# A change to a kernel

A Trainium2 kernel in raw Bass. Each change is traced through the code before it is run; then its result is given, and at the end why.

## The inputs

From the reference program:

~~~python
D_MODEL = 1024
BATCH = 1
SEQ = 256
DEPTH = 2
GRID_W = 64
CTX_LEN = 256
EPS = 1e-6
ROPE_THETA = 10000.0
Q_BLOCK = 128
FOURIER_WIDTH = D_MODEL // 4
FOURIER_GROUPS = 4
FOURIER_GROUP_DIM = FOURIER_WIDTH // FOURIER_GROUPS
DIFF_WIDTH = D_MODEL - FOURIER_WIDTH
DIFF_HEAD_DIM = 64
DIFF_V_DIM = 2 * DIFF_HEAD_DIM
DIFF_HEADS = DIFF_WIDTH // DIFF_V_DIM
IN_WIDTH_EVEN = 3 * DIFF_WIDTH + FOURIER_WIDTH
ATTN_SCALE = DIFF_HEAD_DIM ** -0.5
LAMBDA_STD = 0.1
CONV_WIDTH = 31
D_FF = -(-8 * D_MODEL // (3 * 256)) * 256
N_A_LAYERS = DEPTH // 2
N_B_LAYERS = DEPTH - N_A_LAYERS
D_RNN = D_MODEL
RG_HEADS = 4
RG_BLOCK = D_RNN // RG_HEADS
CONV_W = 4
RG_C = 8.0
HEAD_DIM = 128
N_HEADS = D_MODEL // HEAD_DIM
D_ATT = N_HEADS * HEAD_DIM
MOBA_BLOCK = 256
MOBA_TOPK = 3
Q_CHUNK = 16
NEG_INF = -1e30
_drawn_inputs = setup_inputs
def setup_inputs(seed=0):
    out = dict(first_inputs(seed))
    for name, value in second_inputs(seed + 1).items():
        if name != "x":
            out[name + "_2"] = value
    return out
def setup_inputs(seed=0):
    import zlib
    import numpy as np
    out = dict(_drawn_inputs(seed))
    spreads = {}
    factors = {'ev_lambda_q2': 8.0,
     'od_pw1_b': 8.0,
     'od_dw_b': 6.042,
     'od_ln_g': 3.55,
     'od_ln_b': 7.726,
     'od_pw2_b': 5.187,
     'norm_g_2': 5.685,
     'rg_conv_b_2': 7.574,
     'rg_b_a_2': 8.0,
     'rg_b_x_2': 8.0,
     'kv_norm_g_2': 8.0,
     'kv_mod_b_2': 8.0,
     'final_norm_g_2': 2.795}
    for name, (base, spread) in spreads.items():
        noise = np.random.default_rng([zlib.crc32(name.encode()), seed]).standard_normal(out[name].shape)
        drawn = base * np.exp(spread * noise) if base else spread * noise
        out[name] = jnp.asarray(drawn.astype(out[name].dtype))
    for name, factor in factors.items():
        out[name] = (out[name] * factor).astype(out[name].dtype)
    return out
~~~

## The kernel

This version passes the check below. Parts that the changes do not touch are left out, as marked.

~~~python
from contextlib import ExitStack
import concourse.bass as bass
from concourse import mybir
F32 = mybir.dt.float32
R32 = mybir.dt.float32r
BF16 = mybir.dt.bfloat16
ALU = mybir.AluOpType
ACT = mybir.ActivationFunctionType
AX_X = mybir.AxisListType.X
P = 128
D = 1024
KT = D // P
S = 256
# ... lines 14 to 19 left out
SUB_SCALE = 1.0 - 0.2
# ... lines 21 to 23 left out
RG_CONV = 4
# ... lines 25 to 30 left out
ADA0 = 8
# ... lines 32 to 53 left out
COL = {}
# ... lines 55 to 57 left out
        COL[_name] = _g * P + _r
# ... lines 59 to 86 left out
def build(nc, t_in, out):
    with ExitStack() as ctx:
        sems = {}
        def sem(name):
            if name not in sems:
                sems[name] = ctx.enter_context(nc.semaphore(name))
            return sems[name]
# ... lines 94 to 96 left out
        def place(name, shape, offset, dtype=F32):
            return nc.alloc_sbuf_tensor_at(name, shape, dtype, offset=ARENA + offset)
        KB = 1024
# ... lines 100 to 104 left out
        BIG = 116 * KB
# ... lines 106 to 109 left out
        xn = place("xn", [P, NT, D], S1)
# ... lines 111 to 121 left out
        ident = small("ident", [P, P])
        ones = small("ones", [P, P])
        pcol = small("pcol", [P, 5 * P])
        mcol = small("mcol", [P, 20 * KT])
        mcol_ctx = small("mcol_ctx", [P, 2 * KT])
        silu_c = small("silu_c", [P, 3, KT])
        four_g = small("four_g", [P, 2, 2, P])
        rope = small("rope", [P, NT, 2, 32])
# ... lines 130 to 136 left out
        lam_tmp = small("lam_tmp", [P, 8])
        mx = small("mx", [P, 2, 2])
        nb = small("nb", [P, 2, 2])
        esum = small("esum", [P, 2, 2])
        rsum = small("rsum", [P, 2, 2])
        sp_c = small("sp_c", [P, 8, KT])
# ... lines 143 to 149 stand in the diff
        ctxT_hi = place("ctxT_hi", [P, KT, S], BIG + 32 * KB, R32)
        ctxT_lo = place("ctxT_lo", [P, KT, S], BIG + 40 * KB, R32)
        qT = place("qT", [P, HEADS, S], BIG)
        kT = place("kT", [P, HEADS, KEYS], BIG + 6 * KB)
        v_tok = place("v_tok", [P, 4, DIFF_W], BIG + 18 * KB)
        f_tok = place("f_tok", [P, NT, S], BIG + 30 * KB)
        rope_cos = place("rope_cos", [P, 512], 196 * KB)
        rope_sin = place("rope_sin", [P, 512], 198 * KB)
        rot = place("rot", [P, 2, 512], S1)
# ... lines 159 to 184 left out
        RUP = S + RG_CONV - 1
# ... lines 186 to 206 left out
        bank = [ctx.enter_context(nc.psum_tensor(f"bank{i}", [P, 512], F32)) for i in range(8)]
# ... lines 208 to 214 left out
        def pc(name, k=0, n=1):
            return pcol[:, COL[name] + k:COL[name] + k + n]
# ... lines 217 to 220 left out
        def _(sp):
            def load_unit(u, parts, i=None):
                n = u + ADA0
                if n >= N_LAND:
                    if n - N_LAND < ADA0:
                        sp.wait_ge(sem("ada0_used"), n - N_LAND + 1)
                    else:
                        sp.wait_ge(s_lo, at(n - N_LAND - ADA0 + 1, i, 6))
                slot = n % N_LAND
                for view, src in parts(w_land[slot]):
                    sp.dma_start(view, src).then_inc(landed[slot], 16)
# ... lines 232 to 237 left out
            def cols_pair(wa, ca, wb, cb, j):
                def parts(land):
                    v = land[:, :].rearrange("p (k n) -> p k n", k=4)
                    return [(v[:, :, 256 * h:256 * h + 256], kview(w)[:, 4 * j:4 * j + 4, bass.ds(c, 256)])
                            for h, (w, c) in enumerate(((wa, ca), (wb, cb)))]
# ... lines 243 to 248 left out
            ada = t_in["ada_w"]
            w_in = t_in["ev_w_in"][0]
            def rows(name, src, n, g, r):
                sp.dma_start(prow[r:r + n, g, :], src).then_inc(sem(f"prow{g}"), 16)
            def as_rows(name):
                h = t_in[name]
# ... lines 255 to 259 left out
            def load_rows(g):
                r = 0
                for name, n in ROW_GROUPS[g]:
                    if name == "od_dw_w_a":
                        src = as_rows("od_dw_w")[0:n, :]
                    elif name == "od_dw_w_b":
                        src = as_rows("od_dw_w")[P:P + n, :]
                    elif name in ("mod_b_2_0", "mod_b_2_1"):
                        layer = int(name[-1])
                        src = as_rows("mod_b_2")[n * layer:n * layer + n, :]
                    else:
                        src = as_rows(name)
                    rows(name, src, n, g, r)
# ... lines 273 to 289 stand in the diff
                       lambda j: cols_half(w_in, 768, j), lambda j: cols_half(w_in, 1280, j),
                       lambda j: cols_half(w_in, 1792, j)]
            for c in range(5):
# ... lines 293 to 298 stand in the diff
                    for g in range(4):
                        r = 64 * (g % 2)
                        sp.dma_start(four_w[r:r + 64, g // 2, r:r + 64], t_in["ev_fourier_w"][0, g]).then_inc(sem("four_in"), 16)
            def load_dense(stage, w, n_cols):
                for c in range(n_cols // 512):
                    for j in range(2):
                        load_unit(BASE[stage] + 2 * c + j, cols_half(w, 512 * c, j))
            def load_ffn(layer, loops):
                w1, w3, w2 = (t_in[n][layer] for n in ("ffn_w1", "ffn_w3", "ffn_w2"))
# ... lines 308 to 311 left out
                for n in loops:
                    with sp.Fori(0, n) as i:
# ... lines 314 to 321 left out
            load_dense("out", t_in["ev_w_out"][0], D)
# ... lines 323 to 327 left out
            load_pairs("pw1", t_in["od_pw1_w"][0])
            load_dense("pw2", t_in["od_pw2_w"][0], D)
            load_ffn(1, (5,))
            load_dense("rg_in", t_in["rg_w_in_2"][0], 2 * D)
            load_dense("rg_out", t_in["rg_w_out_2"][0], D)
            load_dense("kv", t_in["w_kv_2"], 2 * D)
            load_dense("att_in", t_in["att_w_in_2"][0], 2 * D)
            load_dense("att_out", t_in["att_w_out_2"][0], D)
            for t in range(NT):
                sp.wait_ge(sem("result"), t + 1)
                sp.dma_start(out[0, t * P:(t + 1) * P, :], xn[:, t, :]).then_inc(sem("stored"), 16)
# ... lines 339 to 344 stand in the diff
            pool.wait_ge(sem("ones"), 2)
            def pow_half(stage, n):
                pool.wait_ge(*seen("ms", stage, 1))
                pool.tensor_tensor(rstd[:, 0:n], ms[:, 0:n], neg_half[:, 0:n], ALU.pow).then_inc(sem("rstd"), 1)
            def pow_tiles(stage):
# ... lines 350 to 359 left out
            ada = [t_in["ada_w"][n] for n in range(2)]
            mod = [t_in["mod_w_2"][n] for n in range(2)]
            pow_half("n_x", NT)
            pow_half("n_ctx", NT)
            for q in range(3):
                load_job(q, ada[0], (q + 2) * D, range(2))
                if q == 2:
                    pool.wait_ge(sem("rot"), 16)
                    pool.dma_start(dft[:, :, :], t_in["k_dft"].rearrange("(t p) n -> p t n", p=P)).then_inc(sem("dft_in"), 16)
                load_job(q, ada[0], (q + 2) * D, range(2, 4))
            load_job(3, ada[0], 5 * D, range(2))
            pool.wait_ge(sem("rot"), 16)
            pool.dma_start(mask[:, :], t_in["k_mask"]).then_inc(sem("mask_in"), 16)
# ... lines 373 to 389 left out
            for n in range(2 * NT):
                t, cols = n // 2, slice(512 * (n % 2), 512 * (n % 2) + 512)
                pool.tensor_tensor(x[:, t, cols], x[:, t, cols], bias_gate[:, cols], ALU.add).then_inc(sem("x_bias"), 1)
# ... lines 393 to 406 left out
            for n, name in enumerate(("rg_w_a_2", "rg_w_x_2")):
                pool.wait_ge(s_step, 8 * 16 - 2 + 2 * n)
                pool.dma_start(rg_w[n][:, :, :, :], t_in[name][0].rearrange("h (k p) j -> p h k j", p=P)).then_inc(sem(f"rg_w{n}"), 16)
# ... lines 410 to 422 left out
        def _(act):
            def split_hi(u, i=None):
                if u >= UNITS:
                    return
                n = u + ADA0
# ... lines 428 to 430 left out
                act.activation(w_hi[u % N_SPLIT][:, :], w_land[n % N_LAND][:, :], ACT.Copy).then_inc(s_hi, 1)
            def norm_square(stage, src, junk):
                for t in range(NT):
                    act.activation(junk[:, t, :], src[:, t, :], ACT.Square,
# ... lines 435 to 443 left out
            def full_hi(stage, full, hi, ks=range(KT)):
                for n, k in enumerate(ks):
                    act.wait_ge(*seen("full", stage, n + 1))
                    act.activation(hi[:, k, :], full[:, k, :], ACT.Copy).then_inc(sem("hi"), 1)
            def tile_hi(stage, full, hi, unit, residual_steps=None):
                for n in range(NT * KT):
# ... lines 450 to 455 left out
                    act.activation(hi[:, k, t * P:t * P + P], full[:, k, t * P:t * P + P], ACT.Copy).then_inc(sem("hi"), 1)
            def gate_copy(stage, dst=None, b=4):
                dst = gate if dst is None else dst
                act.wait_ge(*seen("gmm", stage, 1))
                for h in range(2):
                    act.activation(dst[:, 512 * h:512 * h + 512], bank[b + h][:, :], ACT.Copy).then_inc(sem("gate"), 1)
# ... lines 462 to 478 stand in the diff
                n = turned[0]
                turned[0] += 1
                act.wait_ge(sem("turn"), n + 1)
                act.activation(dst[:, h0:h0 + nh, tok:tok + P],
                               bank[(4, 6)[n % 2]][:, 0:nh * P].rearrange("p (h s) -> p h s", h=nh),
                               ACT.Copy).then_inc(sem("turn_out"), 1)
            def turns(c):
                if c in (0, 1):
                    for t in range(NT):
                        turn_copy(qT, 4 * c, 4 - 2 * c, t * P)
                if c in (2, 3):
                    for src in range(2):
# ... lines 491 to 496 stand in the diff
                    act.wait_ge(*seen("rstd", "n_x", 1))
                    norm_square("n_ctx", ctx_x, ctx_junk)
                if c == 1:
                    act.wait_ge(sem("four_gmm"), 1)
                    act.activation(four_g[:, :, :, :].rearrange("p c f n -> p (c f n)"), bank[2][:, :], ACT.Copy).then_inc(sem("four_gs"), 1)
# ... lines 502 to 510 left out
                if c == 2:
                    act.wait_ge(s_used, 6)
                    for t in range(NT):
                        act.activation(k_ctx[:, t, :], bank[2 + t][:, :], ACT.Copy).then_inc(sem("in_act"), 1)
                if c == 3:
                    act.wait_ge(s_used, 8)
                    act.wait_ge(sem("turn"), 8)
                    for t in range(NT):
                        act.activation(k_ctx[:, t, 0:256], bank[2 + t][:, 0:256], ACT.Copy).then_inc(sem("in_act"), 1)
                        act.activation(v_tok[:, t, 0:256], bank[2 + t][:, 256:512], ACT.Copy).then_inc(sem("in_act"), 1)
                if c == 4:
                    for src, tile in ((0, NT), (1, 0)):
                        act.wait_ge(*((sem("in_lat"), 3) if src == 0 else (s_used, 10)))
                        for t in range(NT):
                            act.activation(v_tok[:, tile + t, 256:768], bank[2 * src + t][:, :], ACT.Copy).then_inc(sem("in_act"), 1)
            for f in range(2):
                act.wait_ge(sem("four_ft"), f + 1)
                act.activation(ftT[:, f, :], bank[4 + f][:, :], ACT.Copy).then_inc(sem("four_fts"), 1)
            ITS = [(h, t) for h in range(HEADS) for t in range(NT)]
            def exps(n):
                for c in range(2):
# ... lines 532 to 534 left out
                    act.activation(prob[:, n % 2, c, :], bank[2 * (n % 2) + c][:, :], ACT.Exp, scale=0.125,
                                   bias=nb[:, n % 2, c:c + 1], accum_out=esum[:, n % 2, c:c + 1]).then_inc(sem("d_exp"), 1)
            def head_out(n):
                h, t = ITS[n]
                act.wait_ge(sem("d_pv"), n + 1)
                act.activation(o_tok[:, t, h * P:h * P + P], bank[6 + n % 2][:, 0:P], ACT.Copy,
                               scale=rsum[:, n % 2, 0:1]).then_inc(sem("d_o"), 1)
            exps(0)
            act.wait_ge(sem("four_y"), 1)
            for f in range(2):
                act.activation(xT_hi[:, HEADS + f, :], bank[6][:, 256 * f:256 * f + 256], ACT.Copy).then_inc(sem("four_hi"), 1)
            for n in range(len(ITS)):
# ... lines 547 to 551 left out
                act.activation(diffT[:, n % 2, :, :].rearrange("p k s -> p (k s)"), bank[4 + n % 2][:, :], ACT.Copy).then_inc(sem("d_diffT"), 1)
# ... lines 553 to 570 left out
            def ffn(layer, loops):
# ... lines 572 to 574 left out
                def silu(c, u, i=None):
                    act.wait_ge(s_used, at(u + 2, i, 6))
                    for t in range(NT):
                        act.activation(silu_g[:, t, :], bank[t][:, 0:256], ACT.Silu).then_inc(sem("silu_g"), 1)
                def hidden_hi(c, i=None):
                    act.wait_ge(sem("h_turn"), at(off + c + 1, i, 2))
                    act.activation(hT_hi[:, :, :].rearrange("p k s -> p (k s)"), bank[6][:, :], ACT.Copy).then_inc(sem("hT_hi"), 1)
# ... lines 582 to 604 left out
            def rows_out(stage, dst, chunks):
                for c in chunks:
# ... lines 607 to 612 left out
                    for t in range(NT):
                        act.activation(dst[:, t, :], bank[2 * (c % 2) + t][:, :], ACT.Copy).then_inc(sem(f"{stage}_tok"), 1)
                    yield c
            tile_hi("n_pw1", xfull, xT_hi, BASE["pw1"] + 2, 4)
            for c in rows_out("pw1", ag_tok, range(4)):
# ... lines 618 to 620 left out
                for e in range(2):
                    act.activation(sig[:, e, :], bank[5][:, 256 * e:256 * e + 256], ACT.Sigmoid,
                                   bias=pc("od_pw1_b", KT + 2 * c + e)).then_inc(sem("pw1_sig"), 1)
                if c >= 1:
                    act.wait_ge(sem("conv_pe"), c)
                for e in range(2):
                    for n in range(PE_TAPS):
                        w = COL["od_dw_w_a"] + (CONV - PE_TAPS + n) * KT + 2 * c + e
                        act.activation(tap_diag[e][:, n, :], ident[:, :], ACT.Copy, scale=pcol[:, w:w + 1]).then_inc(sem("tap_diag"), 1)
# ... lines 630 to 632 left out
            for k in range(KT):
                act.wait_ge(sem("ln_norm"), k + 1)
                act.activation(xfull[:, k, :], csq[:, k, :], ACT.Silu, scale=pc("od_ln_g", k),
                               bias=pc("od_ln_b", k)).then_inc(sem("full"), 1)
                act.wait_ge(*seen("full", "ln", k + 1))
                act.activation(xT_hi[:, k, :], xfull[:, k, :], ACT.Copy).then_inc(sem("hi"), 1)
# ... lines 639 to 649 left out
            def rg_rows(c):
# ... lines 651 to 653 left out
                for t in range(NT):
                    act.activation(rg_tok[:, t, :], bank[2 * (c % 2) + t][:, :], ACT.Copy).then_inc(sem("rg_in_tok"), 1)
            def rg_turned(c, func=ACT.Copy):
                act.wait_ge(sem("rg_in_turn"), c + 1)
                for g in range(2):
                    k = 4 * (c % 2) + 2 * g
                    dst = ru_pad[:, k:k + 2, RG_CONV - 1:RUP] if c < 2 else gT[:, k:k + 2, :]
                    act.activation(dst, bank[4 + g][:, :].rearrange("p (k s) -> p k s", k=2), func).then_inc(sem("rg_turned"), 1)
            def rg_sigmoids(g):
                n, h = RG_GROUPS[g]
                act.wait_ge(sem("rg_gates"), g + 1)
                for e in range(2):
                    k = 2 * h + e
                    dst, b = ((r_gate, "rg_b_a_2"), (i_gate, "rg_b_x_2"))[n]
                    act.activation(dst[:, k, :], bank[6 + g % 2][:, 256 * e:256 * e + 256], ACT.Sigmoid,
                                   bias=pc(b, k)).then_inc(sem("rg_sig"), 1)
                if n == 0:
                    act.wait_ge(sem("rg_conv"), RG_CONV * 4 * (h // 2 + 1))
                    for k in (2 * h, 2 * h + 1):
                        act.wait_ge(sem("rg_sig"), rg_sigs(0, k))
                        act.activation(b_seq[:, k, :], r_gate[:, k, :], ACT.Tanh, scale=sp_c[:, 7, k:k + 1]).then_inc(sem("rg_th"), 1)
# ... lines 675 to 702 left out
            for k in range(0, 4, 2):
                act.activation(gT[:, k:k + 2, :], gT[:, k:k + 2, :], ACT.Silu).then_inc(sem("rg_g"), 1)
# ... lines 705 to 709 left out
            def copies(stage, c, dst):
# ... lines 711 to 714 left out
                for t in range(NT):
                    if c < 2:
                        if c == 1:
                            act.wait_ge(sem(f"{stage}_turn"), t + 1)
                        act.activation(a_tok[:, t, :], bank[2 * (c % 2) + t][:, :], ACT.Copy).then_inc(sem(f"{stage}_tok"), 1)
# ... lines 720 to 723 left out
            for stage, dst, turned_dst in (("kv", av, akT), ("att_in", ag, aqT)):
                if stage == "att_in":
                    full_hi("n_att", kv_full, xT_hi)
                for c in range(4 if stage == "kv" else 2):
                    copies(stage, c, dst)
                    if c < 2:
                        for t in range(NT):
                            n = 2 * c + t
                            act.wait_ge(sem(f"{stage}_turn"), n + 1)
                            act.activation(turned_dst[:, 4 * c:4 * c + 4, t * P:t * P + P],
                                           bank[4 + n % 2][:, :].rearrange("p (h s) -> p h s", h=4),
                                           ACT.Copy).then_inc(sem(f"{stage}_turned"), 1)
# ... lines 736 to 745 left out
            def gate_rows(c):
                act.wait_ge(s_used, base + 2 * c + 2)
                for t in range(NT):
                    act.activation(ag[:, t, 512 * (c - 2):512 * (c - 2) + 512], bank[t][:, :], ACT.Copy).then_inc(sem("att_in_rows"), 1)
            split_hi(base + 6)
            a_exp(0)
            for n, (h, t) in enumerate(A_ITS):
# ... lines 753 to 757 left out
                act.activation(apT[:, n % 2, 0:t + 1, :].rearrange("p k s -> p (k s)"),
                               bank[4 + n % 2][:, 0:(t + 1) * P], ACT.Copy).then_inc(sem("a_apT"), 1)
# ... lines 760 to 770 left out
            for c in range(2):
                for t in range(NT):
                    part = ag[:, t, 512 * c:512 * c + 512]
                    act.activation(part, part, ACT.Silu).then_inc(sem("ag_silu"), 1)
            for k in range(KT):
                act.wait_ge(*seen("tr", "ao", 4 * (k // 2) + 4))
                act.activation(xT_hi[:, k, :], bank[4 + k // 2][:, 256 * (k % 2):256 * (k % 2) + 256], ACT.Copy).then_inc(sem("hi"), 1)
# ... lines 778 to 780 left out
        def _(dve):
            count = [0]
            def link(ins):
                count[0] += 1
                ins.then_inc(sem("dve_chain"), 1)
                dve.wait_ge(sem("dve_chain"), count[0])
            def split_lo(u, i=None):
# ... lines 788 to 791 left out
                dve.tensor_tensor(w_lo[u % N_SPLIT][:, :], w_land[n % N_LAND][:, :],
                                  w_hi[u % N_SPLIT][:, :].bitcast(F32), ALU.subtract).then_inc(s_lo, 1)
# ... lines 794 to 809 left out
            def job_cols(q, i=None):
                v = JOBS[q]
                dve.wait_ge(s_red, at(q + 1, i, 1))
                if i is None:
                    dst, bias = mcol[:, v * KT:v * KT + KT], pcol[:, v * KT + (32 if v >= V_MOD0 else 0):][:, 0:KT]
                else:
                    dst = mcol[:, bass.ds(i * KT + v * KT, KT)]
                    bias = pcol[:, bass.ds(i * KT + (v * KT + (32 if v >= V_MOD0 else 0)), KT)]
                dve.tensor_tensor(dst, COLS[:, 0:KT], bias, ALU.add).then_inc(s_cols, 1)
            def norm_stats(stage, src, dst, n=NT, width=D):
                dve.wait_ge(*seen("ss", stage, n))
                dve.tensor_scalar(ms[:, 0:n], ss[:, 0:n], 1.0 / width, EPS, ALU.mult, ALU.add).then_inc(sem("ms"), 1)
                dve.wait_ge(*seen("rstd", stage, 1))
                if dst is not None:
                    for t in range(NT):
                        dve.tensor_scalar(dst[:, t, :], src[:, t, :], rstd[:, t:t + 1], None, ALU.mult).then_inc(sem("xn"), 1)
            def mod_cols(g, v_scale):
                link(dve.scalar_tensor_tensor(out=a_col[:, :], in0=mc(v_scale), scalar=1.0, in1=g, op0=ALU.add, op1=ALU.mult))
            def full_lo(stage, full, hi, lo, banks, a, b, ks=range(KT), turns=2 * KT, whole=False):
                if whole:
                    dve.wait_ge(*seen("tr", stage, turns))
                def low(n):
                    dve.wait_ge(*seen("hi", stage, n + 1))
                    dve.tensor_tensor(lo[:, ks[n], :], full[:, ks[n], :], hi[:, ks[n], :].bitcast(F32),
                                      ALU.subtract).then_inc(sem("lo"), 1)
                for n, k in enumerate(ks):
                    if not whole and k % 2 == 0:
                        dve.wait_ge(*seen("tr", stage, 2 * k + 4))
                    src = banks[k // 2][:, 256 * (k % 2):256 * (k % 2) + 256]
# ... lines 839 to 846 left out
            def gate_diag(stage, col, dst=None):
                g = (gate if dst is None else dst)[:, :].rearrange("p (k f) -> p k f", k=KT)
                dve.tensor_tensor(g, ident[:, :].unsqueeze(1).broadcast_to([P, KT, P]),
                                  col.unsqueeze(2).broadcast_to([P, KT, P]), ALU.mult).then_inc(sem("diag"), 1)
            parts_done = [0]
            def residual(c, t, b, wait):
# ... lines 853 to 856 left out
                link(dve.tensor_tensor(part, bank[b][:, :], gate[:, cols], ALU.mult))
                dve.tensor_tensor(x[:, t, cols], x[:, t, cols], part, ALU.add).then_inc(sem("xres"), 1)
            def tile_mean(stage, t, squares):
                dve.wait_ge(*seen("ss", stage, squares))
                mean_sq = ms[:, t:t + 1]
                if stage == "n_rg":
                    dve.tensor_scalar(mean_sq, ss[:, t:t + 1], 1.0 / D, EPS, ALU.mult, ALU.add).then_inc(sem("ms"), 1)
                else:
                    link(dve.tensor_tensor(mean_sq, ss[:, 2 * t:2 * t + 1], ss[:, 2 * t + 1:2 * t + 2], ALU.add))
                    dve.tensor_scalar(mean_sq, mean_sq, 1.0 / D, EPS, ALU.mult, ALU.add).then_inc(sem("ms"), 1)
            def tile_normed(stage, t):
                dve.wait_ge(*seen("rstd", stage, t + 1))
                dve.tensor_scalar(xn[:, t, :], x[:, t, :], rstd[:, t:t + 1], None, ALU.mult).then_inc(sem("xn"), 1)
            def tile_operand(stage, full, hi, lo, shift, banks, between, unit, squares=2 * NT):
                def low(n):
# ... lines 872 to 874 left out
                    dve.tensor_tensor(lo[:, k, cols], full[:, k, cols], hi[:, k, cols].bitcast(F32),
                                      ALU.subtract).then_inc(sem("lo"), 1)
                for n in range(NT * KT):
# ... lines 878 to 886 left out
                        split_lo(unit)
                    if n % 4 == 0:
                        dve.wait_ge(*seen("tr", stage, n + 4))
                    dve.tensor_scalar(full[:, k, t * P:t * P + P], bank[banks[t][k // 4]][:, P * (k % 4):P * (k % 4) + P],
                                      a_col[:, k:k + 1], mc(shift, k, 1), ALU.mult, ALU.add).then_inc(sem("full"), 1)
# ... lines 892 to 927 stand in the diff
                link(dve.tensor_tensor(sp_c[:, 3, :], sp_c[:, 1, :], sp_c[:, 4, :], ALU.mult))
                link(dve.tensor_tensor(sp_c[:, 4, :], sp_c[:, 3, :], sp_c[:, 3, :], ALU.mult))
                link(dve.tensor_scalar(sp_c[:, 5, :], sp_c[:, 4, :], 1.0 / 17, 1.0 / 15, ALU.mult, ALU.add))
                for n in range(13, 0, -2):
                    link(dve.tensor_tensor(sp_c[:, 5, :], sp_c[:, 5, :], sp_c[:, 4, :], ALU.mult))
                    link(dve.tensor_scalar(sp_c[:, 5, :], sp_c[:, 5, :], 1.0 / n, None, ALU.add))
                link(dve.tensor_tensor(sp_c[:, 5, :], sp_c[:, 5, :], sp_c[:, 3, :], ALU.mult))
                link(dve.scalar_tensor_tensor(out=sp_c[:, 5, :], in0=sp_c[:, 5, :], scalar=2.0, in1=sp_c[:, 2, :],
                                              op0=ALU.mult, op1=ALU.add))
                dve.tensor_scalar(sp_c[:, 7, :], sp_c[:, 5, :], -RG_C, None, ALU.mult).then_inc(sem("sp_done"), 1)
# ... lines 938 to 947 left out
            dve.wait_ge(sem("rope_in"), 16)
            def rotate(src, t, n):
                m = n // 64
                v = src[:, 0:n].rearrange("p (m h d) -> p m h d", m=m, h=2)
                c4 = rope_cos[:, 0:n].rearrange("p (m h d) -> p m h d", m=m, h=2)
                s4 = rope_sin[:, 0:n].rearrange("p (m h d) -> p m h d", m=m, h=2)
                v2 = src[:, 0:n].rearrange("p (m d) -> p m d", d=32)
                o4 = rot[:, t, 0:n].rearrange("p (m h d) -> p m h d", m=m, h=2)
                for dst, which in ((rope_cos, 0), (rope_sin, 1)):
                    ins = dve.tensor_tensor(dst[:, 0:n].rearrange("p (m d) -> p m d", d=32), v2,
                                            rope[:, t, which, :].unsqueeze(1).broadcast_to([P, 2 * m, 32]), ALU.mult)
                    link(ins)
                dve.tensor_tensor(o4[:, :, 0, :], c4[:, :, 0, :], s4[:, :, 1, :], ALU.subtract).then_inc(sem("rot"), 1)
                dve.tensor_tensor(o4[:, :, 1, :], s4[:, :, 0, :], c4[:, :, 1, :], ALU.add).then_inc(sem("rot"), 1)
            plan = [((s_used, 2), 0, 512, 0), ((s_used, 4), 2, 256, 2), ((sem("in_lat"), 1), 0, 512, 4),
                    ((sem("in_lat"), 2), 0, 256, 8)]
            def take(c):
# ... lines 965 to 968 left out
                for t in range(NT):
                    if c or t:
                        dve.wait_ge(sem("rot"), 4 * c + 2 * t)
                    rotate(bank[b + t], t, n)
                    if c == 1:
                        dve.tensor_copy(f_tok[:, t, :], bank[b + t][:, 256:512]).then_inc(sem("f_tok"), 1)
                    if c == 3:
                        dve.tensor_copy(v_tok[:, NT + t, 0:256], bank[b + t][:, 256:512]).then_inc(sem("v_lat"), 1)
# ... lines 977 to 982 stand in the diff
                    lambda k: mcol_ctx[:, k:k + 1], whole=True)
            split_lo(5)
            take(1)
            job_units(0, range(1))
            split_lo(6)
# ... lines 988 to 1006 left out
            for f in range(2):
                dve.wait_ge(sem("four_hi"), 2)
                dve.tensor_tensor(xT_lo[:, HEADS + f, :], bank[6][:, 256 * f:256 * f + 256],
                                  xT_hi[:, HEADS + f, :].bitcast(F32), ALU.subtract).then_inc(sem("four_lo"), 1)
            job_cols(2)
            def head_square(n):
# ... lines 1013 to 1017 left out
                dve.tensor_tensor_reduce(sq_junk[:, n % 2, :], o, o, 1.0, 0.0, ALU.mult, ALU.add,
                                         ss[:, t * HEADS + h:t * HEADS + h + 1]).then_inc(sem("ss"), 1)
            for n, (h, t) in enumerate(ITS):
# ... lines 1021 to 1026 left out
                link(dve.reciprocal(rsum[:, b, :], esum[:, b, :]))
                link(dve.tensor_scalar(rsum[:, b, 1:2], rsum[:, b, 1:2], esum[:, b, 0:1], lam_tmp[:, 5:6], ALU.mult, ALU.mult))
                if n >= 2:
                    dve.wait_ge(sem("d_turn"), n - 1)
                dve.scalar_tensor_tensor(out=diff[:, b, :], in0=prob[:, b, 1, :], scalar=rsum[:, b, 1:2],
                                         in1=prob[:, b, 0, :], op0=ALU.mult, op1=ALU.add).then_inc(sem("d_diff"), 1)
# ... lines 1033 to 1037 left out
            for t in range(NT):
                o = o_tok[:, t, :].rearrange("p (h e) -> p h e", h=HEADS)
                dve.tensor_tensor(o, o, rstd[:, t * HEADS:t * HEADS + HEADS].unsqueeze(2).broadcast_to([P, HEADS, P]),
                                  ALU.mult).then_inc(sem("xn"), 1)
# ... lines 1042 to 1066 left out
            def ffn(layer, loops, first_job, left):
# ... lines 1068 to 1074 left out
                def hidden_lo(c, i=None):
                    dve.wait_ge(sem("hT_hi"), at(off + c + 1, i, 2))
                    dve.tensor_tensor(hT_lo[:, :, :].rearrange("p k s -> p (k s)"), bank[6][:, :],
                                      hT_hi[:, :, :].rearrange("p k s -> p (k s)").bitcast(F32),
                                      ALU.subtract).then_inc(sem("hT_lo"), 1)
# ... lines 1080 to 1133 left out
            def conv_taps(c):
                dve.wait_ge(sem("pw1_glu"), 2 * c + 2)
                for tap in range(CONV - PE_TAPS):
                    for k in (2 * c, 2 * c + 1):
                        src = u_pad[:, k, tap:tap + S]
# ... lines 1139 to 1147 left out
            def conv_whole(c):
                dve.wait_ge(sem("conv_pe"), c + 1)
                for k in (2 * c, 2 * c + 1):
                    dve.wait_ge(sem("conv"), last_step[k])
                    dve.tensor_tensor(conv[:, k, :], conv[:, k, :], bank[6][:, 256 * (k % 2):256 * (k % 2) + 256],
                                      ALU.add).then_inc(sem("conv_whole"), 1)
# ... lines 1154 to 1213 left out
            for c in range(2):
# ... lines 1215 to 1221 left out
                for tap in range(RG_CONV):
                    w = COL["rg_conv_w_2"] + tap * KT
                    for e in range(4):
                        k = 4 * c + e
                        src = ru_pad[:, k, tap:tap + S]
# ... lines 1227 to 1236 left out
            for k in range(KT):
# ... lines 1238 to 1242 left out
                dve.scalar_tensor_tensor(out=b_seq[:, k, :], in0=y_full[:, k, :], scalar=1.0, in1=b_seq[:, k, :],
                                         op0=ALU.add, op1=ALU.mult).then_inc(sem("rg_m"), 1)
# ... lines 1245 to 1252 left out
            def rg_low(k):
                dve.wait_ge(*seen("hi", "rg", k + 1))
                dve.tensor_tensor(xT_lo[:, k, :], y_full[:, k, :], xT_hi[:, k, :].bitcast(F32),
                                  ALU.subtract).then_inc(sem("lo"), 1)
# ... lines 1257 to 1322 left out
            for k in range(KT):
                dve.wait_ge(*seen("hi", "ao", k + 1))
                dve.tensor_tensor(xT_lo[:, k, :], bank[4 + k // 2][:, 256 * (k % 2):256 * (k % 2) + 256],
                                  xT_hi[:, k, :].bitcast(F32), ALU.subtract).then_inc(sem("lo"), 1)
# ... lines 1327 to 1332 left out
            for t in range(NT):
                if t == 1:
                    tile_normed("n_last", 1)
                dve.wait_ge(*seen("xn", "n_last", t + 1))
                dve.tensor_tensor(xn[:, t, :], xn[:, t, :], last_gate[:, :], ALU.mult).then_inc(sem("result"), 1)
        @block.tensor
        def _(pe):
# ... lines 1340 to 1345 left out
            def half(u, j, hi, lo, banks, last=None, ready=None, ts=range(NT), ks=range(4), part=False):
                wh = w_hi[u % N_SPLIT][:, :].rearrange("p (k n) -> p k n", k=4)
                wl = w_lo[u % N_SPLIT][:, :].rearrange("p (k n) -> p k n", k=4)
                for t in ts:
                    for k in ks:
# ... lines 1351 to 1354 left out
                        kt = 4 * j + k
# ... lines 1356 to 1362 left out
            def turn_norm(stage, src, banks):
                pe.wait_ge(*seen("xn", stage, NT))
                for k in range(KT):
                    for t in range(NT):
                        pe.transpose(banks[k // 2][:, 256 * (k % 2) + t * P:256 * (k % 2) + t * P + P],
                                     src[:, t, k * P:k * P + P], ident[:, :]).then_inc(sem("tr"), 1)
            def turn_tile(stage, t, banks):
                pe.wait_ge(*seen("xn", stage, t + 1))
                for k in range(KT):
                    pe.transpose(bank[banks[t][k // 4]][:, P * (k % 4):P * (k % 4) + P],
                                 xn[:, t, k * P:k * P + P], ident[:, :]).then_inc(sem("tr"), 1)
            def first_chunk(stage, u, banks, turned=False):
                if not turned:
# ... lines 1376 to 1382 left out
            def gate_mm(stage, src=None, b=4):
                src = gate if src is None else src
                pe.wait_ge(*seen("diag", stage, 1))
                for h in range(2):
                    ins = pe.matmul(bank[b + h][:, :], ones[:, :], src[:, 512 * h:512 * h + 512], start=True, stop=True)
# ... lines 1388 to 1396 left out
            def job_reduce(q, i=None):
                pe.wait_ge(s_step, at(8 * q + 8, i, 8))
                if q >= 1:
                    pe.wait_ge(s_cols, at(q, i, 1))
                for k in range(KT):
                    ins = pe.matmul(COLS[:, k:k + 1], job_sum[:, k * P:k * P + P], ones[:, 0:1], start=True, stop=True)
# ... lines 1403 to 1434 stand in the diff
                for src in range(1 if c < 2 else 2):
                    for t in range(NT):
                        n = turned[0]
                        turned[0] += 1
                        if src == 0:
                            pe.wait_ge(sem("rot"), rot_need - 2 * (1 - t))
                        else:
                            pe.wait_ge(sem("in_act"), {2: t + 1, 3: 2 + 2 * t + 1}[c])
                        if n >= 2:
                            pe.wait_ge(sem("turn_out"), n - 1)
                        buf = rot if src == 0 else k_ctx
                        for h in range(nh):
# ... lines 1447 to 1453 stand in the diff
                for side, (event, b) in enumerate(events[c]):
                    for name, n in bank_read[event]:
                        pe.wait_ge(sem(name), n)
                    for j in range(2):
                        u = 2 * c + j
# ... lines 1459 to 1464 left out
                        ins = half(u, j, hi, lo, bank[b:b + 2], last, "n_x" if c == 0 else None)
                    if last is None:
                        ins.then_inc(sem("in_lat"), 1)
                    if c == 1:
                        pe.wait_ge(*seen("full", "n_ctx", KT))
                    if c >= 1 and side == 0:
                        turn_heads(c - 1)
# ... lines 1472 to 1478 stand in the diff
                                            start=True, stop=True)
                    ins.then_inc(sem("four_gmm"), 1)
                    turn_norm("n_ctx", ctx_x, bank[4:8])
                    pe.wait_ge(sem("four_gs"), 1)
            pe.wait_ge(sem("dft_in"), 16)
            pe.wait_ge(sem("f_tok"), 2)
            pe.wait_ge(sem("turn_out"), 12)
            for f in range(2):
                for t in range(NT):
                    ins = pe.matmul(bank[4 + f][:, :], f_tok[:, t, f * P:f * P + P], dft[:, t, :], start=t == 0, stop=t == NT - 1)
# ... lines 1489 to 1498 left out
            def turn_diff(n):
# ... lines 1500 to 1502 left out
                for k in range(4):
                    ins = pe.transpose(bank[4 + n % 2][:, k * P:k * P + P], diff[:, n % 2, k * P:k * P + P], ident[:, :])
# ... lines 1505 to 1536 left out
            pe.wait_ge(*seen("xn", "sub", NT))
            for h in range(HEADS):
                for t in range(NT):
                    pe.transpose(bank[2 + h // 2][:, 256 * (h % 2) + t * P:256 * (h % 2) + t * P + P],
                                 o_tok[:, t, h * P:h * P + P], ident[:, :]).then_inc(sem("tr"), 1)
# ... lines 1542 to 1808 left out
def constants():
    import numpy as np
    ident = np.eye(P, dtype=np.float32)
# ... lines 1812 to 1816 left out
    rope = np.stack([np.cos(ang), np.sin(ang)], axis=1).astype(np.float32)
# ... lines 1818 to 1843 left out
~~~

## The check

Each version is built for the chip and then run in the instruction-level simulator with its race detector on. The run must end, and the outputs must be finite and agree with the reference within bounds. A version can fail by a data race, a semaphore race, a deadlock, NaN or inf, wrong values, a read of memory that it has not written, or a refusal by the build. The simulator fills memory that was never written with NaN and refuses most reads of bytes that still belong to an earlier tile.

## Change 1, to the kernel above

~~~diff
--- before.py
+++ after.py
@@ -143,7 +143,9 @@
         prow = place("prow", [P, 5, P], 112 * KB)
         ctx_x = place("ctx_x", [P, NT, D], BIG)
         ctx_full = place("ctx_full", [P, KT, S], BIG)
-        ada_rows = place("ada_rows", [2, 2 * D], BIG + 8 * KB)
+        ada_rows = place("ada_rows", [P, 2, 512], BIG + 8 * KB)
+        silu_pad = place("silu_pad", [P, KT, 32], BIG + 12 * KB)
+        ada_sel = place("ada_sel", [P, 4], BIG + 13 * KB)
         ctx_junk = place("ctx_junk", [P, NT, D], BIG + 18 * KB)
         lam_in = place("lam_in", [P, 4, 64], BIG + 16 * KB)
         lam_junk = place("lam_junk", [P, 2, 64], BIG + 17 * KB)
@@ -273,17 +275,12 @@
                     r += n
             sp.dma_start(ident[:, :], t_in["k_ident"]).then_inc(sem("ident_in"), 16)
             load_rows(0)
-            sp.dma_start(x[:, :, :], t_in["x"][0].rearrange("(t p) d -> p t d", p=P)).then_inc(sem("x_in"), 16)
             for n in range(4):
                 load_unit(n - ADA0, rows_pair(ada[0], n * 256))
-            load_rows(1)
+            sp.dma_start(x[:, :, :], t_in["x"][0].rearrange("(t p) d -> p t d", p=P)).then_inc(sem("x_in"), 16)
             for n in range(4, 6):
                 load_unit(n - ADA0, rows_pair(ada[0], (n - 4) * 256, D))
-            for g in (2, 3, 4):
-                load_rows(g)
-            sp.dma_start(rope[:, :, :, :], t_in["k_rope"].rearrange("(t p) c d -> p t c d", p=P)).then_inc(sem("rope_in"), 16)
-            for n, name in enumerate(("ev_lambda_q1", "ev_lambda_k1", "ev_lambda_q2", "ev_lambda_k2")):
-                sp.dma_start(lam_in[:, n, :], t_in[name][0:1, :].broadcast_to([P, 64])).then_inc(sem("lam_in"), 16)
+            load_rows(1)
             for n in range(6, ADA0):
                 load_unit(n - ADA0, rows_pair(ada[0], (n - 4) * 256, D))
             in_cols = [lambda j: cols_half(w_in, 0, j), lambda j: cols_pair(w_in, 512, w_in, 3 * DIFF_W, j),
@@ -293,6 +290,11 @@
                 for j in range(2):
                     load_unit(2 * c + j, in_cols[c](j))
                 if c == 0:
+                    for g in (2, 3, 4):
+                        load_rows(g)
+                    sp.dma_start(rope[:, :, :, :], t_in["k_rope"].rearrange("(t p) c d -> p t c d", p=P)).then_inc(sem("rope_in"), 16)
+                    for n, name in enumerate(("ev_lambda_q1", "ev_lambda_k1", "ev_lambda_q2", "ev_lambda_k2")):
+                        sp.dma_start(lam_in[:, n, :], t_in[name][0:1, :].broadcast_to([P, 64])).then_inc(sem("lam_in"), 16)
                     sp.dma_start(ctx_x[:, :, :], t_in["ctx"][0].rearrange("(t p) d -> p t d", p=P)).then_inc(sem("ctx_in"), 16)
                     sp.dma_start(four_c[:, :, :], t_in["k_dft64"].rearrange("c p n -> p c n")).then_inc(sem("four_in"), 16)
                     sp.wait_ge(sem("four_zero"), 1)
@@ -339,6 +341,7 @@
             sp.wait_ge(sem("stored"), 16 * NT)
         @block.gpsimd
         def _(pool):
+            pool.memset(silu_pad[:, :, :], 0.0).then_inc(sem("silu_zero"), 1)
             pool.memset(ones[:, :], 1.0).then_inc(sem("ones"), 1)
             pool.memset(neg_half[:, :], -0.5).then_inc(sem("ones"), 1)
             pool.memset(four_w[:, :, :], 0.0).then_inc(sem("four_zero"), 1)
@@ -462,17 +465,17 @@
             act.wait_ge(sem("cols_in"), 1)
             act.activation(silu_c[:, :, :], pcol[:, COL["c"]:COL["c"] + 24].rearrange("p (c k) -> p c k", c=3),
                            ACT.Silu).then_inc(sem("silu_c"), 1)
+            act.wait_ge(sem("silu_zero"), 1)
+            act.activation(silu_pad[:, :, 0:2], pcol[:, COL["c"]:COL["c"] + 16].rearrange("p (c k) -> p k c", c=2),
+                           ACT.Silu).then_inc(sem("silu_pad"), 1)
             act.wait_ge(sem("x_in"), 16)
             norm_square("n_x", x, xn)
             split_hi(0)
             split_hi(1)
+            act.wait_ge(sem("ada0_used"), ADA0 // 2)
+            act.activation(ada_rows[:, 0, :], bank[0][:, :], ACT.Copy).then_inc(sem("ada0_rows"), 1)
             act.wait_ge(sem("ada0_used"), ADA0)
-            for n in range(4):
-                act.activation(ada_rows[:, 512 * n:512 * n + 512], bank[n][0:2, :], ACT.Copy).then_inc(sem("ada0_rows"), 1)
-            act.wait_ge(sem("lam_dot"), 2)
-            act.activation(lam_tmp[:, 2:4], lam_tmp[:, 0:2], ACT.Exp).then_inc(sem("lam_exp"), 1)
-            act.wait_ge(sem("sp_abs"), 1)
-            act.activation(sp_c[:, 1, :], sp_c[:, 0, :], ACT.Exp, scale=-1.0).then_inc(sem("sp_exp"), 1)
+            act.activation(ada_rows[:, 1, :], bank[1][:, :], ACT.Copy).then_inc(sem("ada0_rows"), 1)
             full_hi("n_x", xfull, xT_hi)
             turned = [0]
             def turn_copy(dst, h0, nh, tok):
@@ -491,6 +494,11 @@
                         for t in range(NT):
                             turn_copy(kT, 4 * (c - 2), 4 - 2 * (c - 2), (S if src == 0 else 0) + t * P)
             for c in range(5):
+                if c == 2:
+                    act.wait_ge(sem("lam_dot"), 2)
+                    act.activation(lam_tmp[:, 2:4], lam_tmp[:, 0:2], ACT.Exp).then_inc(sem("lam_exp"), 1)
+                    act.wait_ge(sem("sp_abs"), 1)
+                    act.activation(sp_c[:, 1, :], sp_c[:, 0, :], ACT.Exp, scale=-1.0).then_inc(sem("sp_exp"), 1)
                 split_hi(2 * c + 2)
                 if c == 0:
                     act.wait_ge(sem("ctx_in"), 16)
@@ -892,36 +900,47 @@
                     if k >= 1:
                         low(n - 1)
                 low(NT * KT - 1)
-            for g in range(5):
-                dve.wait_ge(sem("prow_tr"), g + 1)
+            def rows_turned(g, src):
+                dve.wait_ge(sem("prow_tr"), g + 1 if g < 2 else 5)
                 n = sum(k for _, k in ROW_GROUPS[g])
-                dve.tensor_copy(pcol[:, g * P:g * P + n], bank[4 + g % 4][:, 0:n]).then_inc(sem("cols_in"), 1)
-                if g == 0:
-                    norm_stats("n_x", x, xn)
+                dve.tensor_copy(pcol[:, g * P:g * P + n], src[:, 0:n]).then_inc(sem("cols_in"), 1)
+            dve.wait_ge(sem("ident_in"), 16)
+            by_group = ident[:, :].rearrange("p (e h m) -> p e h m", e=2, h=2)
+            dve.tensor_tensor(ada_sel[:, :].rearrange("p (h c) -> p h c", h=2), by_group[:, 0, :, 0:2], by_group[:, 1, :, 0:2],
+                              ALU.add).then_inc(sem("ada_sel"), 1)
+            rows_turned(0, bank[4])
+            norm_stats("n_x", x, xn)
+            rows_turned(1, bank[5])
             split_lo(0)
             split_lo(1)
-            dve.wait_ge(sem("lam_in"), 64)
-            dve.wait_ge(sem("cols_in"), 5)
-            for n in range(2):
-                dve.tensor_tensor_reduce(lam_junk[:, n, :], lam_in[:, 2 * n, :], lam_in[:, 2 * n + 1, :], 1.0, 0.0,
-                                         ALU.mult, ALU.add, lam_tmp[:, n:n + 1]).then_inc(sem("lam_dot"), 1)
-            lam = pc("rg_lambda_2", 0, KT)
-            link(dve.tensor_scalar(sp_c[:, 2, :], lam, -1.0, 0.0, ALU.mult, ALU.max))
-            dve.scalar_tensor_tensor(out=sp_c[:, 0, :], in0=sp_c[:, 2, :], scalar=2.0, in1=lam,
-                                     op0=ALU.mult, op1=ALU.add).then_inc(sem("sp_abs"), 1)
-            dve.wait_ge(sem("lam_exp"), 1)
-            link(dve.tensor_tensor(lam_tmp[:, 4:5], lam_tmp[:, 3:4], lam_tmp[:, 2:3], ALU.subtract))
-            link(dve.tensor_scalar(lam_tmp[:, 5:6], lam_tmp[:, 4:5], -(1.0 - SUB_SCALE), None, ALU.add))
-            dve.wait_ge(sem("ada0_tr"), 16)
-            turned = bank[0][:, 0:32].rearrange("p (v c) -> p v c", c=2)
-            dve.tensor_tensor(mcol[:, 0:2 * KT], turned[:, :, 0], pcol[:, 0:2 * KT], ALU.add).then_inc(sem("ada0_cols"), 1)
-            dve.tensor_tensor(mcol_ctx[:, :], turned[:, :, 1], pcol[:, 0:2 * KT], ALU.add).then_inc(sem("ada0_cols"), 1)
+            dve.wait_ge(sem("ada0_tr"), 8)
+            dve.wait_ge(sem("cols_in"), 2)
+            turned = bank[2][:, 0:32].rearrange("p (v b h c) -> p v h b c", v=2, b=4, h=2)
+            bias0 = pcol[:, 0:2 * KT].rearrange("p (v h b) -> p v h b", v=2, h=2)
+            for n, dst in enumerate((mcol[:, 0:2 * KT], mcol_ctx[:, :])):
+                dve.tensor_tensor(dst.rearrange("p (v h b) -> p v h b", v=2, h=2), turned[:, :, :, :, n], bias0,
+                                  ALU.add).then_inc(sem("ada0_cols"), 1)
             dve.wait_ge(sem("ada0_cols"), 2)
             mod_cols(pc("mix_norm_g", 0, KT), 1)
             link(dve.scalar_tensor_tensor(out=b_col[:, :], in0=mcol_ctx[:, KT:2 * KT], scalar=1.0,
                                           in1=pc("mix_norm_g", 0, KT), op0=ALU.add, op1=ALU.mult))
             full_lo("n_x", xfull, xT_hi, xT_lo, bank[4:8], lambda k: a_col[:, k:k + 1], lambda k: mc(0, k, 1))
+            def lambda_dots():
+                for g in range(2, 5):
+                    rows_turned(g, bank[3][:, P * (g - 2):P * (g - 1)])
+                dve.wait_ge(sem("lam_in"), 64)
+                for n in range(2):
+                    dve.tensor_tensor_reduce(lam_junk[:, n, :], lam_in[:, 2 * n, :], lam_in[:, 2 * n + 1, :], 1.0, 0.0,
+                                             ALU.mult, ALU.add, lam_tmp[:, n:n + 1]).then_inc(sem("lam_dot"), 1)
+                dve.wait_ge(sem("cols_in"), 5)
+                lam = pc("rg_lambda_2", 0, KT)
+                link(dve.tensor_scalar(sp_c[:, 2, :], lam, -1.0, 0.0, ALU.mult, ALU.max))
+                dve.scalar_tensor_tensor(out=sp_c[:, 0, :], in0=sp_c[:, 2, :], scalar=2.0, in1=lam,
+                                         op0=ALU.mult, op1=ALU.add).then_inc(sem("sp_abs"), 1)
             def softplus_lambda():
+                dve.wait_ge(sem("lam_exp"), 1)
+                link(dve.tensor_tensor(lam_tmp[:, 4:5], lam_tmp[:, 3:4], lam_tmp[:, 2:3], ALU.subtract))
+                link(dve.tensor_scalar(lam_tmp[:, 5:6], lam_tmp[:, 4:5], -(1.0 - SUB_SCALE), None, ALU.add))
                 dve.wait_ge(sem("sp_exp"), 1)
                 link(dve.tensor_scalar(sp_c[:, 3, :], sp_c[:, 1, :], 2.0, None, ALU.add))
                 link(dve.reciprocal(sp_c[:, 4, :], sp_c[:, 3, :]))
@@ -977,6 +996,7 @@
             split_lo(2)
             norm_stats("n_ctx", ctx_x, ctx_x)
             split_lo(3)
+            lambda_dots()
             take(0)
             split_lo(4)
             full_lo("n_ctx", ctx_full, ctxT_hi, ctxT_lo, bank[4:8], lambda k: b_col[:, k:k + 1],
@@ -1403,32 +1423,34 @@
                 ins.then_inc(s_red, 1)
             pe.wait_ge(sem("ident_in"), 16)
             pe.wait_ge(sem("ones"), 2)
-            def turn_rows(g):
+            def turn_rows(g, dst):
                 pe.wait_ge(sem(f"prow{g}"), 16 * len(ROW_GROUPS[g]))
                 n = sum(k for _, k in ROW_GROUPS[g])
-                if g == 4:
-                    pe.wait_ge(sem("cols_in"), 1)
-                pe.transpose(bank[4 + g % 4][:, 0:n], prow[0:n, g, :], ident[0:n, 0:n]).then_inc(sem("prow_tr"), 1)
-            turn_rows(0)
-            pe.wait_ge(sem("silu_c"), 1)
+                pe.transpose(dst[:, 0:n], prow[0:n, g, :], ident[0:n, 0:n]).then_inc(sem("prow_tr"), 1)
+            turn_rows(0, bank[4])
+            def ada0_sums(v):
+                for b in range(4):
+                    pe.matmul(bank[2][:, 16 * v + 4 * b:16 * v + 4 * b + 4], ada_rows[:, v, b * P:b * P + P], ada_sel[:, :],
+                              start=True, stop=True).then_inc(sem("ada0_tr"), 1)
+            pe.wait_ge(sem("silu_pad"), 1)
             for n in range(ADA0):
                 pe.wait_ge(landed[n % N_LAND], 32 * (n // N_LAND + 1))
                 w = w_land[n % N_LAND][:, :].rearrange("p (k n) -> p k n", k=2)
                 for e in range(2):
-                    kt = 2 * (n % 4) + e
                     for h in range(2):
-                        ins = pe.matmul(bank[2 * (n // 4) + h][0:2, :], silu_c[:, 0:2, kt],
-                                        w[:, e, 512 * h:512 * h + 512], start=kt == 0, stop=kt == KT - 1)
+                        r = 32 * (2 * e + h)
+                        ins = pe.matmul(bank[n // 4][r:r + 32, :], silu_pad[:, 2 * (n % 4) + e, :],
+                                        w[:, e, 512 * h:512 * h + 512], start=n % 4 == 0, stop=n % 4 == 3)
                 ins.then_inc(sem("ada0_used"), 1)
                 if n == 5:
-                    for g in range(1, 5):
-                        turn_rows(g)
-                if n == 6:
-                    pe.wait_ge(sem("cols_in"), 5)
+                    turn_rows(1, bank[5])
+                    pe.wait_ge(sem("cols_in"), 2)
                     turn_norm("n_x", xn, bank[4:8])
-            pe.wait_ge(sem("ada0_rows"), 4)
-            for n in range(2 * KT):
-                pe.transpose(bank[0][:, 2 * n:2 * n + 2], ada_rows[0:2, n * P:n * P + P], ident[0:2, 0:2]).then_inc(sem("ada0_tr"), 1)
+            pe.wait_ge(sem("ada_sel"), 1)
+            pe.wait_ge(sem("ada0_rows"), 1)
+            ada0_sums(0)
+            pe.wait_ge(sem("ada0_rows"), 2)
+            ada0_sums(1)
             def turn_heads(c):
                 nh = 4 if c % 2 == 0 else 2
                 rot_need = {0: 4, 1: 8, 2: 12, 3: 16}[c]
@@ -1447,7 +1469,7 @@
                             ins = pe.transpose(bank[(4, 6)[n % 2]][:, h * P:h * P + P], buf[:, t, h * P:h * P + P], ident[:, :])
                         ins.then_inc(sem("turn"), 1)
             turned = [0]
-            bank_read = [[("ada0_cols", 2)], [], [("rot", 4)], [("rot", 8), ("f_tok", 2)], [("rot", 12)],
+            bank_read = [[("ada0_rows", 2)], [("cols_in", 5)], [("rot", 4)], [("rot", 8), ("f_tok", 2)], [("rot", 12)],
                          [("in_act", 2)], [("rot", 16), ("v_lat", 2)], [("in_act", 6)]]
             events = [[(0, 0)], [(1, 2)], [(2, 0), (3, 2)], [(4, 0), (5, 2)], [(6, 0), (7, 2)]]
             for c in range(5):
@@ -1472,7 +1494,10 @@
                     if c >= 3 and side == 0:
                         job_reduce(c - 3)
                 if c == 0:
+                    for g in (2, 3, 4):
+                        turn_rows(g, bank[3][:, P * (g - 2):P * (g - 1)])
                     pe.wait_ge(sem("four_in"), 16 * 5)
+                    pe.wait_ge(sem("ada0_cols"), 2)
                     for m in range(2):
                         for f in range(2):
                             ins = pe.matmul(bank[2][:, 256 * m + P * f:256 * m + P * f + P], four_c[:, m, :], four_w[:, f, :],
~~~

### Trace

1. The diff, hunk by hunk.
 - Placement: `ada_rows` becomes [P,2,512] at BIG+8K. `silu_pad` [P,8,32] goes to BIG+12K and `ada_sel` [P,4] to BIG+13K.
 - Sync queue: `x` loads after four ada units, `prow1` after six. `prow2..4`, `rope` and `lam_in` load after units 0 and 1 of `w_in`.
 - Pool: a memset of `silu_pad` (sem `silu_zero`).
 - ACT: writes `silu_pad`; copies banks 0 and 1 to `ada_rows`; the two Exps move to c==2.
 - DVE: `rows_turned`, `ada_sel`, a new fold from bank 2, `lambda_dots`; the lambda tail moves into `softplus_lambda`.
 - PE: ada matmuls in four 32-row groups of banks 0 and 1, `ada0_sums` in bank 2, late row turns in bank 3, new `bank_read` entries, a wait on `ada0_cols`.

2. Bytes. `ada_rows` is 2*512*4 = 4 KiB, BIG+8K..12K. `silu_pad` is 1 KiB, 12K..13K. `ada_sel` is 16 bytes at 13K. The old `ada_rows` was 8 KiB, 8K..16K, so the new three fit in it, though on 128 partitions instead of 2. `ctx_x` and `ctx_full` end at 8K; `lam_in` starts at 16K. `kT` is 6*512*4 = 12 KiB at 6K..18K and covers all of them, plus `lam_in` and `lam_junk`.

3. Can `kT` be written while `lam_in`, now read later, is live? `kT` is written by ACT in `turns(2)` and `turns(3)`, which need chunk 2 or 3 turned by PE. PE calls `turn_heads(c - 1)`, so `turn_heads(2)` comes at c = 3. ACT has by then passed `act.wait_ge(sem("lam_dot"), 2)` at c==2, and `lam_dot` counts the last accesses to `lam_in` and `lam_junk`. The readers of `ada_rows`, `silu_pad` and `ada_sel` are PE matmuls far ahead of those transposes, and PE matmuls complete in program order. No overlap in time.

4. Is `silu_pad` fully written before PE reads it? Pool zeroes all 256 columns and increments `silu_zero`. ACT waits for 1, then writes columns 0:2 of each k from `pcol`, after `cols_in` 1, the same bytes that `silu_c` reads. The input view `p (c k) -> p k c` gives [P,8,2], equal to the output. PE waits `silu_pad` 1, which covers both writers.

5. Ada matmuls by hand. n=0: bank 0; e=0,h=0 gives r=0; (0,1) r=32; (1,0) r=64; (1,1) r=96. M is 32, K is 128, N is 512: one bank, legal starts. `start=n % 4 == 0` is set four times in one bank; does a later start destroy an earlier group? The Trainium skill's PSUM page gives the zero region as the bank times the quadrants written, so each start clears only its own quadrant. n=1..3 add; n=3 stops. n=4 starts bank 1, n=7 ends it. Row r+c therefore holds the sum over n%4 of k-tile 2*(n%4)+e; the e halves remain to be added. All 128 rows are written, rows past 2 of each group being zero.

6. ACT reads bank 0 after `ada0_used` 4. That increment is on the last matmul of n=3, and the TensorE page says matmuls complete in order. PE is then on bank 1, another bank, so no collision. Bank 1 is read after 8; the next PE writes to banks 0 and 1 are chunk 0, behind `("ada0_rows", 2)`.

7. `ada_sel`: `ident` columns split as 64e+32h+m. Column 2h+c of the result is the unit at 32h+c plus the unit at 64+32h+c, matching r = 32*(2e+h). DVE waits `ident_in` first; PE waits `ada_sel`. `ada0_sums(v)` writes columns 16v+4b+2h+c of bank 2 with feature b*128+m of half h. The DVE view `(v b h c) -> p v h b c` and bias view `(v h b)` place it at v*8+4h+b, the tile of feature 1024v+512h+128b. Last trip: v=1,b=3 writes 28..31. Eight `ada0_tr` increments, wait 8. One PSUM operand, three free dims. Values agree.

8. `mod_cols(pc("mix_norm_g", 0, KT), 1)` now runs after `cols_in` 2 rather than 5. Does that row lie in group 0 or 1? ROW_GROUPS is left out. The bias columns 0:16 are in group 0; waiting for 2 rather than 1 is consistent with the norm rows being in group 1, but the printed lines do not settle it.

9. Early progress. DVE: rows 0, `norm_stats`, rows 1, `split_lo(0)`, `split_lo(1)`. PE at n=5 needs `prow1`, loaded before units 6 and 7, then `cols_in` 2, then xn. Pool's `pow_half("n_x")` and ACT's `norm_square` need only `x_in`, queued after unit 3. If `N_LAND` is under 8, the last ada units wait for `ada0_used`, which needs only units and `silu_pad`. ACT's `split_hi(0)` and `split_hi(1)` wait for units n=8,9, which wait at most for `ada0_used` values PE reaches without ACT's later copies. No cycle.

10. Banks 4 to 7. Row turn 0 is in bank 4, turn 1 in bank 5; `turn_norm` overwrites after `cols_in` 2, which follows both reads. The old wait for bank 4 reuse by g=4 is gone with its use.

11. Chunk 0 tail. PE turns g=2,3,4 into bank 3 columns 0, 128, 256; nothing wrote bank 3 before. DVE's `rows_turned(g>=2)` waits `prow_tr` 5, so no PE write to bank 3 is open. Chunk 1 writes banks 2 and 3 after `cols_in` 5 and, for bank 2, after `four_gs`. The Fourier matmul in bank 2 waits `ada0_cols` 2, the count of the two DVE reads.

12. Does `lambda_dots` lock? DVE comes to it after `split_lo(3)` and `norm_stats("n_ctx")`. PE issues the row turns before `turn_norm("n_ctx")`, and needs for them chunk 0 and the `prow` loads, which sit ahead of units 2 and 3 on the sync queue. Chunk 0 needs `split_lo(0..1)` and `full_lo("n_x")`, all earlier on DVE. ACT reaches c==2 needing `four_gmm` and n_ctx work, among others. It holds at `lam_dot` and `sp_abs`, both set in `lambda_dots`, while DVE's `split_lo(6)`, which needs `split_hi(6)`, comes later. Closed.

13. `softplus_lambda` now also waits `lam_exp`. Its call is left out. Placed after `split_lo(6)` it cannot block, since ACT's Exps precede `split_hi(6)`; a call ahead of `lambda_dots` would hang. `lam_tmp[:, 5:6]` is read only in the head loop.

14. The removed PE wait on `silu_c`: its readers are in left-out job lines. PE now waits on `silu_pad`, a later ACT instruction on a strict FIFO, so the chain PE to DVE still stands behind `silu_c`.

15. `prow` at 112K..114.5K is now read later; its neighbours in the arena are left out. Nothing printed writes there.

16. Weighing: arithmetic, banks and semaphores close in every printed place. Open items are the row grouping, the `softplus_lambda` call and sharers of `prow`, none showing a fault. The riskiest new access is DVE's late read of `lam_in` and bank 3, closed by `act.wait_ge(sem("lam_dot"), 2)` and `("cols_in", 5)`. The forecast is a pass.

Verdict before the run: it passes the check (chance of passing: 84 in 100).

### Result

The version passed the check.

## Why change 1 passed

A near version failed with a data race:

~~~text
PsumBankConflict: PSUM bank conflict (core 0): DVE READ(bank3) and the earlier PE WRITE(bank3) both use PSUM bank 3, partitions 0-31, and nothing orders them: the earlier instruction is PE instruction #109 and engine DVE is only synchronized with PE instructions through #107.
Prior Instruction I-4588 :  PE Matmult wait:S[prow4]>=16 out=[dt.float32@bank3_set+256:[[512, 128], [1, 120]]] in=[dt.float32@ident_70_set:[[128, 120], [1, 120]], dt.float32@prow_91_set+512:[[640, 120], [1, 128]]] start_tensor_calc=True stop_tensor_calc=True is_transpose=True tile_size=(128, 128) tile_position=(0, 0)  update:S[prow_tr]++1
[cut]
~~~

From that version to this one:

~~~diff
--- before.py
+++ after.py
@@ -902,5 +902,5 @@
                 low(NT * KT - 1)
             def rows_turned(g, src):
-                dve.wait_ge(sem("prow_tr"), g + 1)
+                dve.wait_ge(sem("prow_tr"), g + 1 if g < 2 else 5)
                 n = sum(k for _, k in ROW_GROUPS[g])
                 dve.tensor_copy(pcol[:, g * P:g * P + n], src[:, 0:n]).then_inc(sem("cols_in"), 1)
~~~

The easiest place to break was bank 3. After chunk 0, PE turns three row groups into it one after another: `turn_rows(g, bank[3][:, P * (g - 2):P * (g - 1)])` for g = 2, 3, 4, each adding one to `prow_tr`. DVE copies each group out in `lambda_dots`.

The line that keeps it right is `dve.wait_ge(sem("prow_tr"), g + 1 if g < 2 else 5)`: the first copy out of bank 3 starts only when all three transposes are complete.

The near version waited for `g + 1`, so the g = 2 copy could start at 3 and the g = 3 copy at 4. The message shows PE instruction #109, which waits on `prow4` and writes bank 3 at offset 256, against a DVE read of bank 3 synchronized only through PE #107. Two transposes were then uncovered, so the read is likely the g = 2 copy.

The columns are disjoint, but the Trainium skill's PSUM page says that two engines in one bank and quadrant collide whatever the address. The old code put consecutive groups in different banks through `bank[4 + g % 4]`, with `cols_in` guarding the reuse of bank 4 by g = 4, so `g + 1` was enough there.

On a chip. No chip run of this version is shown, and a pass in the simulator leaves that open.

The trace in hindsight. The forecast was right. Step 11 decided it: "DVE's `rows_turned(g>=2)` waits `prow_tr` 5, so no PE write to bank 3 is open." The near run confirms that this wait is what matters.

Step 16 is incomplete where it says the late bank 3 read is "closed by `act.wait_ge(sem("lam_dot"), 2)` and `("cols_in", 5)`". Those protect later overwrites: of `lam_in` by `kT`, and of bank 3 by chunk 1. The bank 3 read itself is closed by `prow_tr` at 5, as step 11 has it.

Steps 8, 13 and 15 rested on left-out lines: the row grouping, the place of the `softplus_lambda` call, and the neighbours of `prow`. The pass settles all three for the simulator. Step 14 concluded without seeing the readers of `silu_c`, which are left out; the pass settles that likewise. Step 9 is too narrow where it says that `pow_half("n_x")` and `norm_square` "need only `x_in`": `pow_half` waits for `ms` from DVE, and `norm_square` stands behind ACT's wait for `cols_in` 1, so both also need row group 0, which is loaded earlier; no cycle follows.

To carry over. When several transposes are moved into the same quadrants of one PSUM bank, with no wait for the reader between them, and another engine reads them piece by piece, check that the first read waits for the last write to that bank, not just for its own columns.
